# A change to a kernel

A Trainium2 kernel in Tile. Each change is traced through the code before it is run; then its result is given, and at the end why.

## The inputs

From the reference program:

~~~python
D_MODEL = 1024
BATCH = 1
SEQ = 1024
DEPTH = 2
GRID_W = 64
CTX_LEN = 256
N_EVEN = (DEPTH + 1) // 2
N_ODD = DEPTH // 2
EPS = 1e-6
CHUNK = 64
Q_BLOCK = 128
ROPE_THETA = 10000.0
MLSTM_HEADS = 4
MLSTM_DH = 128
MLSTM_W = MLSTM_HEADS * MLSTM_DH
HYENA_W = 512
HYENA_ORDER = 2
HYENA_SHORT = 3
HYENA_EMB = 33
HYENA_BANDS = (HYENA_EMB - 1) // 2
HYENA_FFN = 64
HYENA_NFILT = HYENA_ORDER * 2 * HYENA_W
HYENA_FAST_DECAY = 0.3
HYENA_SLOW_DECAY = 1.5
HYENA_TARGET = 1e-2
GDN_HEADS = 4
GDN_DK = 128
GDN_DV = 128
GDN_CONV = 3
MLA_HEADS = 4
MLA_NOPE = 128
MLA_ROPE = 64
MLA_QK = MLA_NOPE + MLA_ROPE
MLA_V = 128
MLA_Q_RANK = 384
MLA_KV_RANK = 256
D_FF = ((8 * D_MODEL // 3 + 127) // 128) * 128
FFN_CONV = 3
EVEN_LAYOUT = (('mq', MLSTM_W), ('mk', MLSTM_W), ('mv', MLSTM_W), ('mo', MLSTM_W),
               ('mi', 2 * MLSTM_HEADS), ('mf', 2 * MLSTM_HEADS), ('hy', (HYENA_ORDER + 1) * HYENA_W))
EVEN_CTX_STATE = ('mk', 'mv', 'mi', 'mf')
F32 = jnp.float32
~~~

The reference program's inputs, by name, type and shape:

~~~text
x: float32 [1, 1024, 1024]
c: float32 [1, 1024]
ctx: float32 [1, 256, 1024]
c_ctx: float32 [1024]
mod_w: float32 [2, 1024, 6144]
mod_b: float32 [2, 6144]
a_w_in: float32 [1, 1024, 3600]
a_i_bias: float32 [1, 8]
a_f_bias: float32 [1, 8]
a_norm_g: float32 [1, 512]
b_conv_w: float32 [1, 3, 1536]
b_conv_b: float32 [1, 1536]
b_f_w1: float32 [1, 33, 64]
b_f_b1: float32 [1, 64]
b_f_w2: float32 [1, 64, 64]
b_f_b2: float32 [1, 64]
b_f_w3: float32 [1, 64, 64]
b_f_b3: float32 [1, 64]
b_f_w4: float32 [1, 64, 2048]
b_f_freq: float32 [1, 64]
b_d: float32 [1, 2, 512]
ab_w_out: float32 [1, 1024, 1024]
cd_w_in: float32 [1, 1024, 2768]
c_conv_w: float32 [1, 3, 1536]
c_conv_b: float32 [1, 1536]
c_a_log: float32 [1, 2, 4]
c_dt_bias: float32 [1, 2, 4]
c_norm_g: float32 [1, 128]
d_q_norm_g: float32 [1, 384]
d_w_q_up: float32 [1, 384, 768]
d_kv_norm_g: float32 [1, 256]
d_w_kv_up: float32 [1, 256, 1024]
d_qn_g: float32 [1, 192]
d_kn_g: float32 [1, 192]
cd_w_out: float32 [1, 1024, 1024]
ffn_w_up: float32 [2, 1024, 5632]
ffn_conv_w: float32 [2, 3, 5632]
ffn_conv_b: float32 [2, 5632]
ffn_w_down: float32 [2, 2816, 1024]
~~~

## The kernel

This version passes the check below. Parts that the changes do not touch are left out, as marked.

~~~python
from contextlib import ExitStack
import concourse.bass as bass
import concourse.tile as tile
from concourse import mybir
from concourse._compat import with_exitstack
F32 = mybir.dt.float32
F32R = mybir.dt.float32r
I32 = mybir.dt.int32
BF16 = mybir.dt.bfloat16
ACTF = mybir.ActivationFunctionType
ALU = mybir.AluOpType
AX = mybir.AxisListType
PSUM = bass.MemoryType.PSUM
D = 1024
KT = 8
LAT = 1024
CTX = 256
TP = LAT + CTX + 2
C0 = LAT + 1
DFF = 2816
NF = DFF // 128
EPS = 1e-6
LAT_CH = [(0, 512), (512, 512)]
ALL_CH = LAT_CH + [(LAT, CTX + 2)]
class State:
    pass
# ... lines 27 to 42 stand in the diff
    with tc.tile_pool(name=f"mw{layer}", bufs=3, reuse_waits="tile") as wp, \
            tc.tile_pool(name=f"mo{layer}", bufs=1, reuse_waits="tile") as op, \
            tc.tile_pool(name=f"mp{layer}", bufs=1, space=PSUM, reuse_waits="tile") as pp, \
            tc.tile_pool(name=f"mq{layer}", bufs=2, space=PSUM, reuse_waits="tile") as pq:
        for gr in range(3):
            ps = pp.tile([128, 512], F32, tag="mp", name="mp")
            for k in range(KT):
                w = wp.tile([128, 2048], F32, tag="mw", name="mw")
                nc.sync.dma_start(out=w, in_=g.ap["mod_w"][layer, gr, k])
                for c in range(4):
                    nc.tensor.matmul(ps[32 * c:32 * c + 32, :], g.sc[:, k, :], w[:, 512 * c:512 * c + 512],
                                     start=(k == 0), stop=(k == KT - 1), tile_position=(0, 32 * c))
            sb = op.tile([128, 512], F32, tag="mo", name="mo")
            nc.scalar.activation(out=sb, in_=ps, func=ACTF.Copy)
            for b in range(4):
# ... lines 58 to 67 left out
def emit_norm(g, layer, x, which, hhi, hlo, with_ctx):
# ... lines 69 to 71 left out
    with tc.tile_pool(name="nq", bufs=2, reuse_waits="tile") as qp, \
            tc.tile_pool(name="ns", bufs=2, reuse_waits="tile") as sp, \
            tc.tile_pool(name="nps", bufs=2, space=PSUM, reuse_waits="tile") as pp, \
# ... lines 75 to 80 left out
        for c0, n, s in chunks:
            nb = n // 128
            ss = pp.tile([128, 4], F32, tag="nss", name="nss")
            sqs = []
            for k in range(KT):
                sq = qp.tile([128, 512], F32, tag=f"nq{k}", name="nq", bufs=1)
                nc.scalar.activation(out=sq[:, :n], in_=x[:, k, c0:c0 + n], func=ACTF.Square)
                sqs.append(sq)
            for b in range(nb):
                for k in range(KT):
                    nc.tensor.matmul(ss[:, b:b + 1], sqs[k][:, 128 * b:128 * b + 128], g.ones[:, 0:1],
# ... lines 92 to 107 left out
def load_w(g, pool, rawp, src, tag):
# ... lines 109 to 111 left out
    hi = pool.tile([128, 1024], F32R, tag=tag + "h", name=tag + "h")
    lo = pool.tile([128, 1024], F32R, tag=tag + "l", name=tag + "l")
# ... lines 114 to 135 left out
def emit_ffn(g, layer, x, h, with_ctx):
# ... lines 137 to 141 left out
    with tc.tile_pool(name=f"fr{layer}", bufs=2, reuse_waits="tile") as rawp, \
            tc.tile_pool(name=f"fw{layer}", bufs=2, reuse_waits="tile") as wp, \
            tc.tile_pool(name=f"fc{layer}", bufs=1, reuse_waits="tile") as cp, \
# ... lines 145 to 148 left out
        for f in range(NF):
# ... lines 150 to 157 left out
            gate, up = cv
# ... lines 159 to 180 left out
def emit_filters(g):
    nc, tc = g.nc, g.tc
    ap = g.ap
    with ExitStack() as es:
        cp = es.enter_context(tc.tile_pool(name="flc", bufs=1, reuse_waits="tile"))
        rp = es.enter_context(tc.tile_pool(name="flr", bufs=2, reuse_waits="tile"))
# ... lines 187 to 203 left out
        with tc.tile_pool(name="flp", bufs=2, space=PSUM, reuse_waits="tile") as pp:
            for i in range(3):
                ps = pp.tile([64, 1536], F32, tag="flp", name="flp")
                src = featT if i == 0 else hdn
# ... lines 208 to 218 left out
        pp = es.enter_context(tc.tile_pool(name="flq", bufs=8, space=PSUM, reuse_waits="tile"))
# ... lines 220 to 227 left out
        for o in range(2):
            for s in range(2):
# ... lines 230 to 232 left out
                order = list(range(1, nt)) + [0]
                l1r = None
                for ti, t in enumerate(order):
                    if s == 0:
                        q0 = 512 * (t % 2) + t // 2
                        hs = hdn[:, q0:q0 + 509:4]
                    else:
                        hs = hdn[:, LAT + 128 * t:LAT + 128 * t + 128]
# ... lines 241 to 308 left out
def emit_hyena(g):
    nc, tc = g.nc, g.tc
    ap = g.ap
    with ExitStack() as es:
# ... lines 313 to 323 left out
        def bank():
            return pp.tile([128, 512], F32, tag="hyp", name="hyp")
        for hf in range(2):
# ... lines 327 to 333 left out
            for o in range(2):
                wh = cp.tile([128, 2, 4, 2, 256], F32R, tag="wh", name="wh")
                wl = cp.tile([128, 2, 4, 2, 256], F32R, tag="wl", name="wl")
                for jt in range(2):
# ... lines 338 to 360 left out
                    U = rp.tile([128, 4, 2, 256], F32, tag="U", name="U")
# ... lines 362 to 376 left out
                    W = t2.rearrange("p a b c -> p (a b) c")
# ... lines 378 to 398 left out
                else:
                    for cb in range(2):
                        cs = slice(128 * cb, 128 * cb + 128)
# ... lines 402 to 432 left out
        def bank():
            return pp.tile([128, 512], F32, tag="hcp", name="hcp")
        tt = nc.vector.tensor_tensor
# ... lines 436 to 485 left out
def transposes(g, ps, srcs):
    for i, (src, dst) in enumerate(srcs):
        g.nc.tensor.transpose(dst, src, g.ident[:src.shape[0], :src.shape[0]])
# ... lines 489 to 497 left out
def emit_even_in(g, h, m):
# ... lines 499 to 501 left out
    with ExitStack() as es:
        pp = es.enter_context(tc.tile_pool(name="eip", bufs=2, space=PSUM, reuse_waits="tile"))
        pt = es.enter_context(tc.tile_pool(name="eit", bufs=2, space=PSUM, reuse_waits="tile"))
        with tc.tile_pool(name="evw", bufs=1, reuse_waits="tile") as vp:
# ... lines 506 to 528 left out
        for j in range(25):
# ... lines 530 to 534 left out
            elif j < 9:
                dst = (m.kT if j < 5 else m.qT)[:, (j - 1) % 4]
                for a, b, n in ((0, 0, LAT), (LAT, C0, CTX)):
                    nc.scalar.activation(out=dst[:, a:a + n], in_=ps[:, b:b + n], func=ACTF.Copy,
                                         scale=(128 ** -0.5 if j < 5 else 1.0))
# ... lines 540 to 544 left out
            elif j < 21:
# ... lines 546 to 549 left out
                src = [co[:, 512 * (t % 2) + t // 2:512 * (t % 2) + t // 2 + 509:4] for t in range(8)] + \
# ... lines 551 to 566 left out
def emit_mlstm(g, m):
    nc, tc = g.nc, g.tc
    ap = g.ap
    tt = nc.vector.tensor_tensor
    ts = nc.vector.tensor_scalar
    act = nc.scalar.activation
    NC = 10
    with ExitStack() as es:
# ... lines 575 to 579 left out
        ts(maskf, tri, 1.0, 1e30, op0=ALU.subtract, op1=ALU.mult)
# ... lines 581 to 587 left out
        tt(out=selt, in0=selc[:, 0], in1=selc[:, 1], op=ALU.add)
# ... lines 589 to 610 left out
        with tc.tile_pool(name="mlq", bufs=2, space=PSUM, reuse_waits="tile") as pq, \
# ... lines 612 to 631 left out
            for i in range(NC):
                for d in range(2):
# ... lines 634 to 636 left out
                    last = 128 * c + (127 if d == 0 else 0)
# ... lines 638 to 668 left out
        wk = es.enter_context(tc.tile_pool(name="mlw", bufs=2, reuse_waits="tile"))
        hs = B([128, NC, 4, 128], "hs")
# ... lines 671 to 674 left out
        seen = set()
        for i in range(NC):
            for d in range(2):
                c = orders[d][i]
                cs = slice(128 * c, 128 * c + 128)
# ... lines 680 to 685 left out
                Dm = wk.tile([128, 4, 128], F32, tag="Dm", name="Dm")
                for hh in range(4):
                    act(out=Dm[:, hh], in_=R[:, hh], func=ACTF.Exp, bias=cv[:, c, d, hh:hh + 1])
                S = pS.tile([128, 4, 128], F32, tag="S", name="S")
# ... lines 690 to 742 left out
                ss = wk.tile([128, 4], F32, tag="ss", name="ss")
                junk = wk.tile([128, 128], F32, tag="junk", name="junk")
                for hh in range(4):
                    act(out=junk, in_=hs[:, c, hh], func=ACTF.Square, accum_out=ss[:, hh:hh + 1])
                rs = wk.tile([128, 4], F32, tag="rs", name="rs")
# ... lines 748 to 753 left out
                mo = wk.tile([128, 4, 128], F32, tag="mmo", name="mmo")
# ... lines 755 to 758 left out
def emit_out(g, layer, x, wname, with_ctx):
# ... lines 760 to 763 left out
    with tc.tile_pool(name="oum", bufs=1, reuse_waits="tile") as mp, tc.tile_pool(name="our", bufs=2, reuse_waits="tile") as rawp, \
            tc.tile_pool(name="ouw", bufs=2, reuse_waits="tile") as wp, tc.tile_pool(name="oup", bufs=4, space=PSUM, reuse_waits="tile") as pp:
# ... lines 766 to 779 left out
def emit_even(g):
# ... lines 781 to 783 left out
    with ExitStack() as es:
        hs = ExitStack()
        hp = hs.enter_context(tc.tile_pool(name="evh", bufs=1, side="right", reuse_waits="tile"))
        hh = hp.tile([128, KT, TP], F32R, name="hh0")
        hl = hp.tile([128, KT, TP], F32R, name="hl0")
        with tc.tile_pool(name="evx", bufs=1, reuse_waits="tile") as xp:
# ... lines 790 to 807 left out
def log1p_small(nc, pool, out, e, shape, tag):
    tt = nc.vector.tensor_tensor
    ts = nc.vector.tensor_scalar
# ... lines 811 to 813 left out
    ts(z, e, 2.0, None, op0=ALU.add)
    nc.vector.reciprocal(out=z, in_=z)
    tt(out=z, in0=e, in1=z, op=ALU.mult)
    tt(out=w, in0=z, in1=z, op=ALU.mult)
# ... lines 818 to 821 left out
    ts(out, q, 2.0, None, op0=ALU.mult)
def emit_odd_in(g, h, m):
    nc, tc = g.nc, g.tc
    ap = g.ap
    with ExitStack() as es:
        pp = es.enter_context(tc.tile_pool(name="oip", bufs=2, space=PSUM, reuse_waits="tile"))
# ... lines 828 to 833 left out
        def norm_tok(src, n, scale):
            ss = op.tile([128, 10], F32, tag="oss", name="oss")
            rs = op.tile([128, 10], F32, tag="ors", name="ors")
            junk = op.tile([128, 128], F32, tag="ojk", name="ojk")
            for c in range(n):
                nc.scalar.activation(out=junk, in_=src(c), func=ACTF.Square, accum_out=ss[:, c:c + 1])
            nc.vector.tensor_scalar(ss[:, :n], ss[:, :n], EPS, None, op0=ALU.add)
            rsqrt_newton(nc, op, rs[:, :n], ss[:, :n], [128, n], f"on{n}")
            for c in range(n):
                nc.vector.tensor_scalar(src(c), src(c), rs[:, c:c + 1], scale, op0=ALU.mult, op1=ALU.mult)
        for j in range(23):
            lat = 9 <= j < 20
            w = load_w(g, wp, rawp, ap["c_w"][j], "cw")
            ps = pp.tile([128, 1536], F32, tag="oip", name="oip")
            dense(g, ps, w, h, LAT_CH if lat else ALL_CH)
# ... lines 849 to 851 left out
            elif j < 13:
                n = LAT if lat else TP
                nch = 8 if lat else 10
# ... lines 855 to 860 left out
                for b in range(0, nch, 4):
# ... lines 862 to 864 left out
                    nc.scalar.activation(out=qt[:, b:b + nb], in_=pst[:, :nb], func=ACTF.Copy)
                if kind == 1:
                    nc.sync.dma_start(out=g.vtd[:, :, hh].rearrange("c p d -> p c d"), in_=qt)
                    continue
                src = lambda c: qt[:, c]
                norm_tok(src, nch, 1.0 if kind == 0 else 128 ** -0.5)
# ... lines 871 to 873 left out
                for b in range(0, nch, 4):
                    nb = min(4, nch - b)
                    pst = pt.tile([128, 4, 128], F32, tag="oit", name="oit")
                    transposes(g, pst, [(src(b + q), pst[:, q]) for q in range(nb)])
                    nc.scalar.activation(out=dT[:, hh, 128 * b:128 * (b + nb)], in_=pst[:, :nb], func=ACTF.Copy)
            elif j < 17:
                so = op.tile([128, LAT], F32, tag="oco", name="ogo", bufs=2)
                nc.scalar.activation(out=so, in_=ps[:, :LAT], func=ACTF.Silu)
                nc.sync.dma_start(out=g.ggd[:, j - 13], in_=so)
            elif j < 20:
                so = op.tile([128, LAT], F32, tag="oco", name="ogo", bufs=2)
                nc.scalar.activation(out=so, in_=ps[:, :LAT], func=ACTF.Copy)
                nc.sync.dma_start(out=g.lqd[:, j - 17], in_=so)
            else:
                np_ = 128 if j < 22 else 64
                dst = g.lkvd[:, j - 20] if j < 22 else g.lkrd
                so = op.tile([128, TP], F32, tag="oco", name="olo", bufs=2)
# ... lines 891 to 906 stand in the diff
    tt = nc.vector.tensor_tensor
    ts = nc.vector.tensor_scalar
    stt = nc.vector.scalar_tensor_tensor
    act = nc.scalar.activation
    mm = nc.tensor.matmul
    NC = 10
    v4 = lambda t: t.rearrange("p n (a b) -> p n a b", b=4)
    with ExitStack() as es:
        cp = es.enter_context(tc.tile_pool(name="gdc", bufs=1, reuse_waits="tile"))
        B = lambda shape, name, dt=F32: cp.tile(shape, dt, name=name)
        mask = B([128, 2, 128], "gmask", BF16)
        idb = B([128, 128], "gidb", BF16)
        nc.vector.tensor_copy(idb, g.ident)
        gm = B([128, 4, 32], "gm")
        nc.sync.dma_start(out=gm, in_=ap["gmask"])
# ... lines 922 to 924 left out
        ngg = B([128, 1], "ngg")
        nc.sync.dma_start(out=ngg, in_=ap["c_ng"])
# ... lines 927 to 929 left out
        ngc, eg, neg, kdw, egl = [B([128, NC, 8], "gq" + str(i)) for i in range(5)]
        pos = {c: i for i, c in enumerate(sum(GDN_GROUPS, []))}
        with tc.tile_pool(name="gdt", bufs=1, reuse_waits="tile") as tp, \
                tc.tile_pool(name="gdq", bufs=2, space=PSUM, reuse_waits="tile") as pq:
            T = lambda shape, name, dt=F32: tp.tile(shape, dt, name=name)
# ... lines 935 to 941 left out
            ts(maskf, tri, 1.0, 1e30, op0=ALU.subtract, op1=ALU.mult)
            nc.vector.tensor_copy(mask, maskf)
            selt = T([64, 4], "gselt")
            nc.vector.tensor_reduce(
                out=selt, in_=g.ident[0:64, 0:64].rearrange("p (a q b) -> p b a q", a=2, b=4)[:, :, :, 0:3],
                op=ALU.add, axis=AX.XY)
            nc.vector.tensor_copy(sel, selt[:, :, None].to_broadcast([64, 4, 128]))
# ... lines 949 to 956 left out
            act(out=e, in_=e, func=ACTF.Exp, scale=-1.0)
            log1p_small(nc, tp, sp, e, [128, NC, 8], "gl")
            stt(out=sp, in0=gcol[:, :, 32:40], scalar=0.0, in1=sp, op0=ALU.max, op1=ALU.add)
            stt(out=lv, in0=v4(sp), scalar=-1.0, in1=v4(ea[:, None, :].to_broadcast([128, NC, 8])),
                op0=ALU.mult, op1=ALU.mult)
            pb = pq.tile([128, 2, NC, 2, 4], F32, tag="gdq", name="gpb")
            for d in range(2):
                mm(pb[:, 0, :, d], tri[:, d], lv[:, :, d], start=True, stop=True)
            mm(pb[:, 1], g.ones, lv, start=True, stop=True)
            gc = T([128, NC, 8], "ggc")
            act(out=v4(gc), in_=pb[:, 0], func=ACTF.Copy)
            act(out=v4(egl), in_=pb[:, 1], func=ACTF.Copy)
            ts(ngc, gc, -1.0, None, op0=ALU.mult)
            tt(out=kdw, in0=egl, in1=gc, op=ALU.subtract)
            act(out=kdw, in_=kdw, func=ACTF.Exp)
            act(out=egl, in_=egl, func=ACTF.Exp)
            act(out=eg, in_=gc, func=ACTF.Exp)
            ts(neg, eg, -1.0, None, op0=ALU.mult)
            part = T([128, NC, 8], "gpart", BF16)
            for q in range(3):
                nc.vector.tensor_copy(part, gc)
                nc.vector.tensor_copy(lq[:, :, :, q], v4(part))
                if q < 2:
                    tt(out=v4(gc), in0=v4(gc), in1=lq[:, :, :, q], op=ALU.subtract)
            for c in range(NC):
# ... lines 982 to 988 stand in the diff
        sk = es.enter_context(tc.tile_pool(name="gdk", bufs=2, reuse_waits="tile"))
        pp = es.enter_context(tc.tile_pool(name="gdp", bufs=8, space=PSUM, reuse_waits="tile"))
        def bank(n=128):
# ... lines 992 to 1003 stand in the diff
                Dm = []
                for d in range(2):
                    R = bank()
                    mm(R, idb, mask[:, d, None, :].to_broadcast([128, 4, 128]), start=True, stop=False)
                    for hh in range(4):
                        mm(R[:, hh], sel[32 * d:32 * d + 12, hh], gr[32 * d:32 * d + 12, cs], start=False, stop=(hh == 3))
                    D = wk.tile([128, 4, 128], F32, tag=f"gD{d}", name="gD")
# ... lines 1011 to 1022 stand in the diff
                        mm(Q[:, hh], m.kT[:, hh, cs], m.qT[:, hh, cs], start=True, stop=True)
                    for d in range(2):
# ... lines 1025 to 1031 stand in the diff
            if n < 16:
                nc.gpsimd.memset(bt, 0.0)
                nc.gpsimd.memset(Ad, 0.0)
            p0 = pos[cl[0]]
            for d in range(2):
                nc.gpsimd.tensor_copy(bt[:, 16 * d:16 * d + n].rearrange("p (c h) -> p c h", h=4),
# ... lines 1038 to 1056 stand in the diff
            tt(out=AX_, in0=AX_, in1=BX.rearrange("p b s -> p s b")[:, :, :, None].to_broadcast([128, 16, 2, 16]), op=ALU.mult)
            nc.gpsimd.memset(TX, 0.0)
            for bl in range(2):
                nc.vector.tensor_copy(fl4(TX)[:, 16 * bl:16 * bl + 496:33], BX[:, bl])
            for s in range(1, 16):
                o = pd[:, :, :s, :s]
# ... lines 1063 to 1070 stand in the diff
            Ut = W([128, 2, 16, 32], "Ut")
            for d in range(2):
                tt(out=Lt[:, d, 0:n].rearrange("p m (b k) -> p m b k", b=2),
                   in0=Td[:, :, 16 * d:16 * d + n].rearrange("p k m -> p m k")[:, :, None, :].to_broadcast([128, n, 2, 16]),
                   in1=gm[:, 1].rearrange("p (b k) -> p b k", b=2)[:, None].to_broadcast([128, n, 2, 16]), op=ALU.mult)
                nc.vector.transpose(out=flat(Ut[:, d, 0:n]), in_=flat(Lt[:, d, 0:n]))
            Tm = [Lt[:, 0], Ut[:, 1]]
# ... lines 1078 to 1084 stand in the diff
                U = bank(32)
                for i in range(n):
                    for q in range(4):
                        mm(U[q4(q), i], Ao[q4(q), d, i], Tm[d][q4(q), i], start=True, stop=True, tile_position=(32 * q, 32 * q))
                act(out=Us[:, d, 0:n], in_=U[:, 0:n], func=ACTF.Copy)
                yield 1
            for d in range(2):
                Z = bank(32)
                for i in range(n):
                    for q in range(4):
                        mm(Z[q4(q), i], Us[q4(q), d, i], Vm[d][q4(q), i], start=True, stop=True, tile_position=(32 * q, 32 * q))
                tt(out=Vm[d][:, 0:n], in0=Vm[d][:, 0:n], in1=Z[:, 0:n], op=ALU.subtract)
                nc.vector.transpose(out=flat(Tm[d][:, 0:n]), in_=flat(Vm[d][:, 0:n]))
                for q in range(4):
                    act(out=Vf[q4(q), d, 0:n, q4(q)], in_=Vm[d][q4(q), 0:n], func=ACTF.Copy)
                yield 1
            Us = W([128, 2, 16, 32], "Us")
            pairs = [((0, 1), (2, 3)), ((3, 2), (1, 0))]
            for d in range(2):
# ... lines 1104 to 1110 stand in the diff
            T2 = W([128, 16, 64], "tm")
            for d in range(2):
                Z = bank(32)
                for a, b in pairs[d]:
                    for i in range(n):
                        mm(Z[q4(a), i], Us[q4(b), d, i], Vm[d][q4(b), i], start=True, stop=True, tile_position=(32 * b, 32 * a))
                    ts(Vf[q4(a), d, 0:n, q4(b)], Z[q4(a), 0:n], -1.0, None, op0=ALU.mult)
                a, b = pairs[d][0]
                ra = slice(64 * d, 64 * d + 64)
                nc.gpsimd.memset(T2[ra, 0:n], 0.0)
                Zt = bank(32)
                for i in range(n):
                    mm(Zt[q4(b), i], Vm[d][q4(b), i], Us[q4(b), d, i], start=True, stop=True, tile_position=(32 * b, 32 * b))
                loc = lambda q: q4(q % 2)
                ts(T2[q4(b), 0:n, loc(a)], Zt[q4(b), 0:n], -1.0, None, op0=ALU.mult)
                for q in (a, b):
                    nc.gpsimd.tensor_copy(T2[q4(q), 0:n, loc(q)], Tm[d][q4(q), 0:n])
                yield 1
            U2 = W([128, 16, 64], "Ac")
            for d in range(2):
                ra, rb = slice(64 * d, 64 * d + 64), slice(64 - 64 * d, 128 - 64 * d)
# ... lines 1132 to 1138 stand in the diff
                    Z = bank(64)
                    for i in range(8):
                        mm(Z[ra, i], U2[rb, j + i], Vf[rb, d, j + i, rb], start=True, stop=True, tile_position=(64 - 64 * d, 64 * d))
                    ts(Vf[ra, d, j:j + 8, rb], Z[ra], -1.0, None, op0=ALU.mult)
# ... lines 1143 to 1149 stand in the diff
            def fetch(c):
                k = sk.tile([128, 4, 128], F32, tag=f"k{d}", name="k")
                nc.sync.dma_start(out=k, in_=g.ktd[c])
# ... lines 1153 to 1260 stand in the diff
    tt = nc.vector.tensor_tensor
    ts = nc.vector.tensor_scalar
    stt = nc.vector.scalar_tensor_tensor
    act = nc.scalar.activation
    with ExitStack() as es:
        cp = es.enter_context(tc.tile_pool(name="mac", bufs=1, reuse_waits="tile"))
        B = lambda shape, name, dt=F32: cp.tile(shape, dt, name=name)
        qtok = B([128, 8, 4, 128], "qtok")
        qrt = B([128, 8, 4, 64], "qrt")
        ktok = B([128, 10, 4, 128], "mktok")
        krt = B([128, 10, 4, 64], "krt")
        vtok = B([128, 10, 4, 128], "mvtok")
        gn = B([128, 2], "mgn")
        nc.sync.dma_start(out=gn, in_=ap["d_gn"])
        with tc.tile_pool(name="map", bufs=1, reuse_waits="tile") as tp, tc.tile_pool(name="maw", bufs=2, reuse_waits="tile") as wk, \
                tc.tile_pool(name="maq", bufs=2, space=PSUM, reuse_waits="tile") as pq, tc.tile_pool(name="mar", bufs=2, space=PSUM, reuse_waits="tile") as pr:
            T = lambda shape, name, dt=F32, tag=None: tp.tile(shape, dt, name=name, tag=tag or name)
# ... lines 1278 to 1280 left out
            for i in range(2):
                nc.sync.dma_start(out=gr[:, i], in_=ap["d_gr"][i:i + 1, :].to_broadcast([128, 64]))
            tabs = T([128, 2, 4, 8, 32], "rtab")
            for i in range(2):
                for t, (f, hf) in enumerate(((0, 0), (1, 1), (1, 0), (0, 1))):
                    tt(out=tabs[:, i, t], in0=cs_[:, f],
                       in1=gr[:, i, None, 32 * hf:32 * hf + 32].to_broadcast([128, 8, 32]), op=ALU.mult)
            gl = T([128, 5], "mgl")
            nc.sync.dma_start(out=gl, in_=ap["d_gl"])
            def latent(src, kt, n, nch, g0, nm):
                x = T([128, kt, n], nm + "x", F32, "latx")
                nc.sync.dma_start(out=x, in_=src)
                hi = T([128, kt, n], nm + "h", F32R, "lath")
                lo = T([128, kt, n], nm + "l", F32R, "latl")
                ss = pr.tile([128, 10], F32, tag="mar", name="mss")
                for k in range(kt):
                    sq = T([128, n], nm + "s", F32, "lats")
                    act(out=sq, in_=x[:, k], func=ACTF.Square)
                    for c in range(nch):
                        nc.tensor.matmul(ss[:, c:c + 1], sq[:, 128 * c:128 * c + 128], g.ones[:, 0:1],
# ... lines 1301 to 1304 left out
                ts(a[:, :nch], ss[:, :nch], 1.0 / (128 * kt), EPS, op0=ALU.mult, op1=ALU.add)
                rsqrt_newton(nc, tp, r[:, :nch], a[:, :nch], [128, nch], nm + "n")
                for k in range(kt):
                    act(out=x[:, k], in_=x[:, k], func=ACTF.Copy, scale=gl[:, g0 + k:g0 + k + 1])
                    split(nc, x[:, k], hi[:, k], lo[:, k])
                return hi, lo, r
            def weights(src, kt, n, nm):
                raw = T([128, kt, n], nm + "r", F32, "wtr")
                nc.sync.dma_start(out=raw, in_=src)
                hi = T([128, kt, n], nm + "h", F32R, "wth")
                lo = T([128, kt, n], nm + "l", F32R, "wtl")
# ... lines 1316 to 1318 left out
                a = wk.tile([128, 4, 32], F32, tag="ra", name="ra")
                b = wk.tile([128, 4, 32], F32, tag="rb", name="rb")
# ... lines 1321 to 1327 left out
            for c in range(8):
# ... lines 1329 to 1337 left out
                ss = wk.tile([128, 2, 4], F32, tag="mss2", name="mss2")
# ... lines 1339 to 1343 left out
                rs = wk.tile([128, 4], F32, tag="mrs2", name="mrs2")
# ... lines 1345 to 1354 left out
            for c in range(10):
# ... lines 1356 to 1358 left out
                sk = wk.tile([128, 64], F32, tag="msk", name="msk")
# ... lines 1360 to 1377 left out
                ss = wk.tile([128, 2, 4], F32, tag="mss2", name="mss2")
# ... lines 1379 to 1381 left out
                rs = wk.tile([128, 4], F32, tag="mrs2", name="mrs2")
# ... lines 1383 to 1386 left out
        wk = es.enter_context(tc.tile_pool(name="mav", bufs=2, reuse_waits="tile"))
        pS = es.enter_context(tc.tile_pool(name="maS", bufs=2, space=PSUM, reuse_waits="tile"))
# ... lines 1389 to 1391 left out
        def prep_k(hh):
# ... lines 1393 to 1399 left out
            for b in range(0, 10, 4):
# ... lines 1401 to 1409 left out
                kd = wk.tile([128, 4, 2, 64], F32, tag="kd2", name="kd2", bufs=1)
# ... lines 1411 to 1436 left out
        def scores(kk, qq, q):
            qs = slice(128 * q, 128 * q + 128)
            S = pS.tile([128, 1536], F32, tag="maS", name="maS")
# ... lines 1440 to 1446 left out
        def softmax(S):
            mx = wk.tile([128, 1], F32, tag="mx", name="mx")
            nc.vector.tensor_reduce(out=mx, in_=S[:, :NK], op=ALU.max, axis=AX.X, negate=True)
            sm = wk.tile([128, 1], F32, tag="sm", name="sm")
# ... lines 1451 to 1458 left out
        def pv(hh, qp):
# ... lines 1460 to 1463 left out
            mo = wk.tile([128, 256], F32, tag="mao", name="mao")
            act(out=mo, in_=po, func=ACTF.Copy)
            nc.sync.dma_start(out=g.mixd[:, 4 + hh, 256 * qp:256 * qp + 256], in_=mo)
        for n, (hh, qp, q) in enumerate(units):
# ... lines 1468 to 1501 left out
def make_state(ctx, tc, ap):
# ... lines 1503 to 1511 left out
    g.sc = cp.tile([128, KT, 32], F32, name="sc")
# ... lines 1513 to 1529 left out
    g.ggd = dp.tile([128, 4, LAT], F32, name="ggd")
# ... lines 1531 to 1533 left out
    g.mixd = dp.tile([128, KT, LAT + CTX], F32, name="mixd")
    g.ktd = dp.tile([10, 128, 4, 128], F32, name="ktd")
    g.vtd = dp.tile([10, 128, 4, 128], F32, name="vtd")
    g.od = dp.tile([8, 128, 4, 128], F32, name="od")
# ... lines 1538 to 1554 left out
    with tc.tile_pool(name="hf0", bufs=1, reuse_waits="tile") as hp:
        hh = hp.tile([128, KT, TP], F32R, name="hh1")
# ... lines 1557 to 1566 left out
def layer_one(g, ctx, out, upto):
    nc, tc = g.nc, g.tc
    emit_mods(g, 1)
    with ExitStack() as es:
        hs = ExitStack()
        hp = hs.enter_context(tc.tile_pool(name="odh", bufs=1, side="right", reuse_waits="tile"))
        hh = hp.tile([128, KT, TP], F32R, name="hh2")
        hl = hp.tile([128, KT, TP], F32R, name="hl2")
        with tc.tile_pool(name="odx", bufs=1, reuse_waits="tile") as xp:
# ... lines 1576 to 1587 left out
    with tc.tile_pool(name="hf1", bufs=1, reuse_waits="tile") as hp:
        hh = hp.tile([128, KT, LAT], F32R, name="hh3")
# ... lines 1590 to 1598 left out
def _hilo(a):
    import numpy as np
    a = np.asarray(a, np.float32)
    hi = _round12(a)
    return np.stack([hi, a - hi])
def _constants():
# ... lines 1605 to 1628 left out
    gm = np.zeros((128, 4, 32), f4)
# ... lines 1630 to 1639 left out
    col = np.tile(np.arange(64), 16).astype(f4)
# ... lines 1641 to 1647 left out
    cs = np.stack([np.cos(ang), np.sin(ang)])
    f = cs.reshape(2, 2, 128, 4, 256).transpose(2, 0, 3, 1, 4)
    c["dft"] = _hilo(f)
    gi = (cs / 1024.0).reshape(2, 256, 4, 2, 128).transpose(4, 0, 2, 3, 1)
# ... lines 1652 to 1654 left out
    cs = np.stack([np.cos(ang), np.sin(ang)])
# ... lines 1656 to 1686 left out
    gates = np.zeros((D, 128), f4)
# ... lines 1688 to 1700 left out
    gates = np.zeros((D, 128), f4)
# ... lines 1702 to 1718 left out
    wk = p["d_w_kv_up"][0].reshape(256, 4, 256)
    wk = np.concatenate([wk[:, :, :128].reshape(256, 512), wk[:, :, 128:].reshape(256, 512)], 1)
# ... lines 1721 to 1739 left out
~~~

## The check

Each version is built for the chip and then run in the instruction-level simulator with its race detector on. The run must end, and the outputs must be finite and agree with the reference within bounds. A version can fail by a data race, a semaphore race, a deadlock, NaN or inf, wrong values, a read of memory that it has not written, or a refusal by the build. The simulator fills memory that was never written with NaN and refuses most reads of bytes that still belong to an earlier tile. Tile gives a tile its slot at its first write; tiles of one tag take their slots in the order in which the code first writes them, while other ready work may be reordered; a deadlock over slots is found when the kernel is built. The race detector takes semaphore waits and drains, with what follows from them, as order. Queue order serves between TensorE's matmuls and transposes, except in the row-tile case below; on another engine it does not order a compute instruction's write after an earlier compute instruction's read, whatever the distance. It also counts as data races, when nothing orders them, two engines on one PSUM bank and 32-partition quadrant, reads included; two matmuls from different row tiles of one tiling mode into one bank and quadrant; and two Pool instructions in which different Q7 cores both read or both write the same 16 partitions, the cores being counted from each operand's start partition. A wait on an engine's compute instruction covers its earlier compute instructions. Most reads of SBUF or PSUM bytes last written under another tensor's name are refused, padding included.

## Change 1, to the kernel above

~~~diff
--- before.py
+++ after.py
@@ -27,16 +27,24 @@
 def split(nc, src, hi, lo):
     nc.scalar.activation(out=hi, in_=src, func=ACTF.Copy)
     nc.vector.tensor_tensor(out=lo, in0=src, in1=hi.bitcast(F32), op=ALU.subtract)
-def rsqrt_newton(nc, pool, out, a, shape, tag):
+def rsqrt_steps(nc, pool, out, a, shape, tag):
     t = pool.tile(shape, F32, tag=tag + "t", name=tag + "t")
     nh = pool.tile(shape, F32, tag=tag + "n", name=tag + "n")
     nc.vector.tensor_scalar(out.bitcast(I32), a.bitcast(I32), 1, None, op0=ALU.logical_shift_right)
+    nc.vector.tensor_scalar(nh, a, -0.5, None, op0=ALU.mult)
+    yield 1
     nc.vector.tensor_scalar(out.bitcast(I32), out.bitcast(I32), -1, 0x5F3759DF, op0=ALU.mult, op1=ALU.add)
-    nc.vector.tensor_scalar(nh, a, -0.5, None, op0=ALU.mult)
+    yield 1
     for _ in range(4):
         nc.vector.tensor_tensor(out=t, in0=out, in1=out, op=ALU.mult)
+        yield 1
         nc.vector.tensor_tensor(out=t, in0=t, in1=nh, op=ALU.mult)
+        yield 1
         nc.vector.scalar_tensor_tensor(out=out, in0=t, scalar=1.5, in1=out, op0=ALU.add, op1=ALU.mult)
+        yield 1
+def rsqrt_newton(nc, pool, out, a, shape, tag):
+    for _ in rsqrt_steps(nc, pool, out, a, shape, tag):
+        pass
 def emit_mods(g, layer):
     nc, tc = g.nc, g.tc
     mt = g.modT[layer]
@@ -891,16 +899,20 @@
                 nc.scalar.activation(out=so[:np_, :], in_=ps[:np_, :TP], func=ACTF.Copy)
                 for a, b, n in segs:
                     nc.sync.dma_start(out=dst[:, a:a + n], in_=so[:np_, b:b + n])
-GDN_REUSE = {(3, 0): (0, 0), (3, 1): (6, 1), (4, 0): (1, 0), (4, 1): (7, 1)}
+GDN_REUSE = {(3, 0): (0, 0), (4, 1): (7, 1)}
 GDN_GROUPS = [[8, 9, 0, 7], [1, 6, 2, 5], [3, 4]]
 SCAN_ORDER = [[8, 9] + list(range(8)), [9, 8] + list(range(7, -1, -1))]
-def weave(main, filler, per=1):
-    live = True
-    for _ in main:
-        for _ in range(per):
-            if live:
-                live = next(filler, None) is not None
-    return live
+def weave(main, filler, rate):
+    credit = 0.0
+    for w in main:
+        credit += w * rate
+        while credit >= 1.0:
+            credit -= 1.0
+            if next(filler, None) is None:
+                credit = -1e9
+def drain(gen):
+    for _ in gen:
+        pass
 def emit_gdn(g, m):
     nc, tc = g.nc, g.tc
     ap = g.ap
@@ -982,7 +994,7 @@
                 pr = pq.tile([64, 128], F32, tag="gdq", name="gpr")
                 nc.tensor.transpose(pr, l64[:, c], g.ident)
                 act(out=gr[:, 128 * c:128 * c + 128], in_=pr, func=ACTF.Copy)
-        ap_ = es.enter_context(tc.tile_pool(name="gdA", bufs=1, reuse_waits="tile"))
+        ap_ = es.enter_context(tc.tile_pool(name="gdA", bufs=2, reuse_waits="tile"))
         vp = es.enter_context(tc.tile_pool(name="gdV", bufs=1, reuse_waits="tile"))
         tp = es.enter_context(tc.tile_pool(name="gdT", bufs=1, reuse_waits="tile"))
         wk = es.enter_context(tc.tile_pool(name="gdw", bufs=1, reuse_waits="tile"))
@@ -992,12 +1004,10 @@
             return pp.tile([128, 512], F32, tag="pb", name="pb").rearrange("p (a b) -> p a b", b=n)
         V, AT = {}, {}
         q4 = lambda q: slice(32 * q, 32 * q + 32)
-        def pre(gi):
+        As, Vs = {}, {}
+        def pre_a(gi):
             cl = GDN_GROUPS[gi]
-            n = 4 * len(cl)
-            A = ap_.tile([128, 2, 16, 128], F32, tag="A", name="A")
-            Vf = vp.tile([128, 2, n, 128], F32, tag=f"V{gi}", name="V")
-            nc.gpsimd.memset(Vf[:, :, 0:n], 0.0)
+            A = As[gi] = ap_.tile([128, 16, 128], F32, tag="A", name="A")
             for ci, c in enumerate(cl):
                 cs = slice(128 * c, 128 * c + 128)
                 hs = slice(4 * ci, 4 * ci + 4)
@@ -1011,12 +1021,10 @@
                     for hh in range(4):
                         act(out=D[:, hh], in_=R[:, hh], func=ACTF.Exp, bias=ngc[:, c, 4 * d + hh:4 * d + hh + 1])
                     Dm.append(D)
+                yield 1
                 K = bank()
                 for hh in range(4):
                     mm(K[:, hh], m.kT[:, hh, cs], m.kT[:, hh, cs], start=True, stop=True)
-                for d in range(2):
-                    tt(out=A[:, d, hs], in0=K, in1=Dm[d], op=ALU.mult)
-                yield 1
                 if c < 8:
                     Q = bank()
                     for hh in range(4):
@@ -1025,7 +1033,15 @@
                         s_ = GDN_REUSE.get((c, d), (c, d))
                         AT[c, d] = tp.tile([128, 4, 128], F32, tag=f"AT{s_[0]}{s_[1]}", name="AT")
                         tt(out=AT[c, d], in0=Q, in1=Dm[d], op=ALU.mult)
-                    yield 1
+                tt(out=Dm[0], in0=Dm[0], in1=Dm[1], op=ALU.add)
+                tt(out=A[:, hs], in0=K, in1=Dm[0], op=ALU.mult)
+                yield 1.5
+        def pre_b(gi):
+            cl = GDN_GROUPS[gi]
+            n = 4 * len(cl)
+            A = As[gi]
+            Vf = vp.tile([128, 2, n, 128], F32, tag=f"V{gi}", name="V")
+            nc.gpsimd.memset(Vf[:, :, 0:n], 0.0)
             W = lambda shape, tag: wk.tile(shape, F32, tag=tag, name=tag)
             bt = W([128, 32], "bt")
             Ad = W([128, 16, 32], "Ad")
@@ -1038,19 +1054,19 @@
                                       bg[:, p0:p0 + len(cl), 4 * d:4 * d + 4])
             BX = W([128, 2, 16], "BX")
             nc.vector.transpose(out=BX.rearrange("p a b -> p (a b)"), in_=bt)
-            Ac = W([128, 2, 16, 32], "Ac")
+            Ac = W([128, 16, 32], "Ac")
             for q in range(4):
-                act(out=Ac[q4(q), :, 0:n], in_=A[q4(q), :, 0:n, q4(q)], func=ACTF.Copy)
+                act(out=Ac[q4(q), 0:n], in_=A[q4(q), 0:n, q4(q)], func=ACTF.Copy)
             flat = lambda t: t.rearrange("p a b -> p (a b)")
             tm = W([128, 2, 16, 32], "tm")
-            nc.vector.transpose(out=flat(tm[:, 1, 0:n]), in_=flat(Ac[:, 1, 0:n]))
-            for d, src in ((0, Ac[:, 0, 0:n]), (1, tm[:, 1, 0:n])):
+            nc.vector.transpose(out=flat(tm[:, 1, 0:n]), in_=flat(Ac[:, 0:n]))
+            for d, src in ((0, Ac[:, 0:n]), (1, tm[:, 1, 0:n])):
                 tt(out=tm[:, d, 0:n], in0=src, in1=gm[:, 0, None, :].to_broadcast([128, n, 32]), op=ALU.mult)
                 tt(out=Ad[:, :, 16 * d:16 * d + n].rearrange("p k m -> p m k"), in0=tm[:, d, 0:n, 0:16],
                    in1=tm[:, d, 0:n, 16:32], op=ALU.add)
             yield 1
-            AX_ = W([128, 16, 2, 16], "AX")
-            TX = W([128, 16, 2, 16], "TX")
+            ATX = W([128, 2, 16, 2, 16], "Us")
+            AX_, TX = ATX[:, 0], ATX[:, 1]
             pd = W([128, 2, 15, 15], "pd")
             fl4 = lambda t: t.rearrange("p a b c -> p (a b c)")
             nc.vector.transpose(out=fl4(AX_), in_=flat(Ad))
@@ -1063,8 +1079,7 @@
                 tt(out=o, in0=AX_[:, s, :, None, 0:s].to_broadcast([128, 2, s, s]),
                    in1=TX[:, 0:s, :, 0:s].rearrange("p k b j -> p b k j"), op=ALU.mult)
                 nc.vector.tensor_reduce(out=TX[:, 0:s, :, s].rearrange("p k b -> p b k"), in_=o, op=ALU.add, axis=AX.X)
-                if s % 5 == 0:
-                    yield 1
+                yield 0.4 + 0.001 * s * s
             Td = W([128, 16, 32], "Ad")
             nc.vector.transpose(out=flat(Td), in_=fl4(TX))
             Lt = W([128, 2, 16, 32], "Lt")
@@ -1078,7 +1093,7 @@
             Vm = [Ut[:, 0], Lt[:, 1]]
             Ao = W([128, 2, 16, 32], "tm")
             for d in range(2):
-                tt(out=Ao[:, d, 0:n], in0=Ac[:, d, 0:n], in1=gm[:, 2 + d, None, :].to_broadcast([128, n, 32]), op=ALU.mult)
+                tt(out=Ao[:, d, 0:n], in0=Ac[:, 0:n], in1=gm[:, 2 + d, None, :].to_broadcast([128, n, 32]), op=ALU.mult)
             yield 1
             Us = W([128, 2, 16, 32], "Us")
             for d in range(2):
@@ -1104,7 +1119,7 @@
                 U = bank(32)
                 for a, b in pairs[d]:
                     for i in range(n):
-                        mm(U[q4(b), i], A[q4(a), d, i, q4(b)], Tm[d][q4(a), i], start=True, stop=True,
+                        mm(U[q4(b), i], A[q4(a), i, q4(b)], Tm[d][q4(a), i], start=True, stop=True,
                            tile_position=(32 * a, 32 * b))
                     act(out=Us[q4(b), d, 0:n], in_=U[q4(b), 0:n], func=ACTF.Copy)
                 yield 1
@@ -1132,7 +1147,7 @@
                 for j in range(0, n, 8):
                     U = bank(64)
                     for i in range(8):
-                        mm(U[rb, i], A[ra, d, j + i, rb], T2[ra, j + i], start=True, stop=True, tile_position=(64 * d, 64 - 64 * d))
+                        mm(U[rb, i], A[ra, j + i, rb], T2[ra, j + i], start=True, stop=True, tile_position=(64 * d, 64 - 64 * d))
                     act(out=U2[rb, j:j + 8], in_=U[rb], func=ACTF.Copy)
                 yield 1
                 for j in range(0, n, 8):
@@ -1143,7 +1158,7 @@
                 for ci, c in enumerate(cl):
                     V[c, d] = Vf[:, d, 4 * ci:4 * ci + 4]
                 yield 1
-        seen = set()
+        sums = {}
         def scan(d):
             S = None
             order = SCAN_ORDER[d]
@@ -1153,108 +1168,124 @@
                 v = sk.tile([128, 4, 128], F32, tag=f"v{d}", name="v")
                 nc.sync.dma_start(out=v, in_=g.vtd[c])
                 return k, v
-            nxt = fetch(order[0])
+            col = lambda t, c, hh: t[:, c, 4 * d + hh:4 * d + hh + 1]
+            def weigh(c, k):
+                for hh in range(4):
+                    act(out=k[:, hh], in_=k[:, hh], func=ACTF.Copy, scale=col(kdw, c, hh))
+                return k
+            k, v = fetch(order[0])
+            kd = weigh(order[0], k)
             for i in range(NC):
                 c = order[i]
                 cs = slice(128 * c, 128 * c + 128)
-                k, v = nxt
+                lat = c < 8
                 if i + 1 < NC:
-                    nxt = fetch(order[i + 1])
-                col = lambda t, hh: t[:, c, 4 * d + hh:4 * d + hh + 1]
-                lat = c < 8
-                last = lat and c in seen
-                if last:
-                    prev = wk.tile([128, 4, 128], F32, tag="prv", name="prv")
-                    nc.sync.dma_start(out=prev, in_=g.od[c])
-                    gg = wk.tile([128, 4, 128], F32, tag="ggl", name="ggl")
-                    nc.sync.dma_start(out=gg, in_=g.ggd[:, :, cs])
-                kd = None
-                if i < NC - 1:
-                    kd = wk.tile([128, 4, 128], F32, tag=f"kd{d}", name="kd")
-                    for hh in range(4):
-                        act(out=kd[:, hh], in_=k[:, hh], func=ACTF.Copy, scale=col(kdw, hh))
+                    kn, vnx = fetch(order[i + 1])
                 if S is not None:
                     kS = bank()
                     for hh in range(4):
                         mm(kS[:, hh], m.kT[:, hh, cs], S[:, hh], start=True, stop=True)
-                    r = wk.tile([128, 4, 128], F32, tag=f"r{d}", name="r")
                     for hh in range(4):
-                        stt(out=r[:, hh], in0=kS[:, hh], scalar=col(neg, hh), in1=v[:, hh], op0=ALU.mult, op1=ALU.add)
-                else:
-                    r = v
+                        stt(out=v[:, hh], in0=kS[:, hh], scalar=col(neg, c, hh), in1=v[:, hh], op0=ALU.mult, op1=ALU.add)
+                yield 1
+                vn = bank()
+                for hh in range(4):
+                    mm(vn[:, hh], V[c, d][:, hh], v[:, hh], start=True, stop=True)
+                vs = wk.tile([128, 4, 128], F32, tag=f"vs{d}", name="vs")
+                act(out=vs, in_=vn, func=ACTF.Copy)
                 if lat:
                     qS = bank()
                     for hh in range(4):
                         mm(qS[:, hh], m.qT[:, hh, cs], S[:, hh], start=True, stop=True)
-                    oi = wk.tile([128, 4, 128], F32, tag=f"oi{d}", name="oi")
-                    for hh in range(4):
-                        act(out=oi[:, hh], in_=qS[:, hh], func=ACTF.Copy, scale=col(eg, hh))
-                yield 1
-                vn = bank()
-                for hh in range(4):
-                    mm(vn[:, hh], V[c, d][:, hh], r[:, hh], start=True, stop=True)
-                vs = wk.tile([128, 4, 128], F32, tag=f"vs{d}", name="vs")
-                act(out=vs, in_=vn, func=ACTF.Copy)
                 yield 1
                 if i < NC - 1:
                     up = bank()
                     for hh in range(4):
                         mm(up[:, hh], kd[:, hh], vs[:, hh], start=True, stop=True)
-                    Sn = sk.tile([128, 4, 128], F32, tag=f"S{d}", name="S")
                     if S is None:
-                        nc.vector.tensor_copy(Sn, up)
+                        S = wk.tile([128, 4, 128], F32, tag=f"S{d}", name="S")
+                        nc.vector.tensor_copy(S, up)
                     else:
                         for hh in range(4):
-                            stt(out=Sn[:, hh], in0=S[:, hh], scalar=col(egl, hh), in1=up[:, hh], op0=ALU.mult, op1=ALU.add)
-                    S = Sn
-                if not lat:
-                    yield 2
-                    continue
-                oa = bank()
+                            stt(out=S[:, hh], in0=S[:, hh], scalar=col(egl, c, hh), in1=up[:, hh], op0=ALU.mult, op1=ALU.add)
+                if lat:
+                    oa = bank()
+                    for hh in range(4):
+                        mm(oa[:, hh], AT[c, d][:, hh], vs[:, hh], start=True, stop=True)
+                    oi = wk.tile([128, 4, 128], F32, tag=f"oi{d}", name="oi")
+                    for hh in range(4):
+                        act(out=oi[:, hh], in_=qS[:, hh], func=ACTF.Copy, scale=col(eg, c, hh))
+                    tt(out=oi, in0=oa, in1=oi, op=ALU.add)
+                    if i < 6:
+                        nc.sync.dma_start(out=g.od[c], in_=oi)
+                    else:
+                        nc.gpsimd.tensor_tensor(out=sums[i][:, d], in0=sums[i][:, d], in1=oi, op=ALU.add)
+                if i < NC - 1:
+                    k, v = kn, vnx
+                    if i < NC - 2:
+                        kd = weigh(order[i + 1], k)
+                yield 2
+        sc = [scan(0), scan(1)]
+        gates = []
+        def step(i):
+            if i >= 5 and i < NC - 1:
+                sm = sums[i + 1] = wk.tile([128, 2, 4, 128], F32, tag=("Lt", "Ut", "Us", "tm")[i - 5], name="sm")
+                for d in range(2):
+                    nc.sync.dma_start(out=sm[:, d], in_=g.od[SCAN_ORDER[d][i + 1]])
+            for _ in range(3):
+                for d in range(2):
+                    next(sc[d])
+                    yield 1
+        def scans(lo, hi):
+            for i in range(lo, hi):
+                yield from step(i)
+        def finish(i):
+            sm = sums[i]
+            ss = wk.tile([128, 8], F32, tag="gss", name="gss")
+            rs = wk.tile([128, 8], F32, tag="grs", name="grs")
+            junk = wk.tile([128, 128], F32, tag="gjk", name="gjk")
+            for d in range(2):
                 for hh in range(4):
-                    mm(oa[:, hh], AT[c, d][:, hh], vs[:, hh], start=True, stop=True)
-                tt(out=oi, in0=oa, in1=oi, op=ALU.add)
-                if not last:
-                    seen.add(c)
-                    nc.sync.dma_start(out=g.od[c], in_=oi)
-                    yield 2
-                    continue
-                tt(out=oi, in0=prev, in1=oi, op=ALU.add)
-                ss = wk.tile([128, 4], F32, tag="gss", name="gss")
-                rs = wk.tile([128, 4], F32, tag="grs", name="grs")
-                junk = wk.tile([128, 128], F32, tag="gjk", name="gjk")
-                for hh in range(4):
-                    act(out=junk, in_=oi[:, hh], func=ACTF.Square, accum_out=ss[:, hh:hh + 1])
-                yield 2
-                ts(ss, ss, 1.0 / 128, EPS, op0=ALU.mult, op1=ALU.add)
-                rsqrt_newton(nc, wk, rs, ss, [128, 4], "grq")
-                tt(out=oi, in0=oi, in1=rs[:, :, None].to_broadcast([128, 4, 128]), op=ALU.mult)
+                    act(out=junk, in_=sm[:, d, hh], func=ACTF.Square, accum_out=ss[:, 4 * d + hh:4 * d + hh + 1])
+                yield 1
+            ts(ss, ss, 1.0 / 128, EPS, op0=ALU.mult, op1=ALU.add)
+            yield from rsqrt_steps(nc, wk, rs, ss, [128, 8], "grq")
+            for d in range(2):
+                c = SCAN_ORDER[d][i]
+                cs = slice(128 * c, 128 * c + 128)
+                tt(out=sm[:, d], in0=sm[:, d], in1=rs[:, 4 * d:4 * d + 4, None].to_broadcast([128, 4, 128]), op=ALU.mult)
+                yield 1
                 oT = bank()
-                transposes(g, oT, [(oi[:, hh], oT[:, hh]) for hh in range(4)])
-                mo = prev
-                stt(out=mo, in0=oT, scalar=ngg, in1=gg, op0=ALU.mult, op1=ALU.mult)
-                nc.sync.dma_start(out=g.mixd[:, 0:4, cs], in_=mo)
-        sc = [scan(0), scan(1)]
-        def scans(steps):
-            left = [steps, steps]
-            while any(left):
-                for d in range(2):
-                    if left[d]:
-                        r = next(sc[d], None)
-                        if r is None:
-                            left[d] = 0
-                        elif r == 2:
-                            left[d] -= 1
-                        yield 1
-        for _ in pre(0):
-            pass
-        for gi, steps in ((1, 3), (2, 2)):
-            f = scans(steps)
-            weave(pre(gi), f)
-            for _ in f:
-                pass
-        for _ in scans(NC):
-            pass
+                transposes(g, oT, [(sm[:, d, hh], oT[:, hh]) for hh in range(4)])
+                yield 1
+                gt = gates[c // 4][:, :, c % 4]
+                stt(out=gt, in0=oT, scalar=ngg, in1=gt, op0=ALU.mult, op1=ALU.mult)
+                nc.sync.dma_start(out=g.mixd[:, 0:4, cs], in_=gt)
+                yield 1
+        def chain(*gens):
+            for x in gens:
+                yield from x
+        drain(pre_a(0))
+        f = pre_a(1)
+        weave(pre_b(0), f, 0.25)
+        drain(f)
+        f = chain(scans(0, 3), pre_a(2))
+        weave(pre_b(1), f, 0.6)
+        drain(f)
+        f = scans(3, 5)
+        weave(pre_b(2), f, 0.35)
+        drain(f)
+        for q in range(2):
+            gt = ap_.tile([128, 4, 4, 128], F32, tag="A", name="gt")
+            nc.sync.dma_start(out=gt, in_=g.ggd[:, :, 512 * q:512 * q + 512])
+            gates.append(gt)
+        drain(scans(5, 7))
+        f = finish(6)
+        for i in range(7, NC):
+            weave(step(i), f, 4)
+            drain(f)
+            f = finish(i)
+        drain(f)
 def emit_mla(g):
     nc, tc = g.nc, g.tc
     ap = g.ap
~~~

### Trace

1. The hunks, in order.
- `rsqrt_steps`: the same DVE ops as a generator, with `nh` computed earlier.
- `GDN_REUSE` drops `(3, 1)` and `(4, 0)`; `weave` takes a rate; `drain` is new.
- Pool `gdA` goes to `bufs=2`; tag `A` shrinks to [128,16,128].
- `pre_a`/`pre_b` split; `A = K*(Dm[0]+Dm[1])`; `Ac` loses its `d` axis.
- `ATX` under tag `Us` replaces tags `AX` and `TX`.
- The matmuls read `A` without `d`.
- `scan`: `k`, `v` and `S` are updated in place; `qS` (tag `pb`) is read later; `sums` on tags Lt, Ut, Us, tm; a Pool add.
- `step`, `finish`, `gates` on tag `A`; a new driver.

2. `rsqrt_steps`: `nh` reads only `a`, and every caller passes `out` distinct from `a`. The values are unchanged.

3. Does the merged `A` still give each direction its values? `Dm[d]` is exp of `R`, which starts from `mask` = (tri−1)·1e30, so each is zero outside its triangle. Off the diagonal the sum equals the live direction. The block reads `A[q4(a), i, q4(b)]` with pairs (0,1),(2,3) for d=0 and (3,2),(1,0) for d=1, and `A[ra, j+i, rb]`, lie wholly in one triangle. The diagonal 32-blocks go through `gm[:, 0]` and `gm[:, 2 + d]`. For d=1 the transpose brings the lower triangle up, and the same mask applies. The build of `gm` is left out. The loop `o = pd[:, :, :s, :s]` uses `AX_[:, s, :, None, 0:s]`, only columns below s, so the doubled diagonal is not consumed there. `Dm[0]` is overwritten after the `AT[c, 0]` product has read it, in program order.

4. Tag `Us` with `wk` bufs=1: `ATX` is [128,2,16,2,16], 4096 B, equal to `Us`. Its last reader is `transpose(out=flat(Td), in_=fl4(TX))`, before the first `Us` write. `AX_` is fully written by the transpose and `TX` by `memset(TX, 0.0)`. The next group's `ATX` follows the last `Us` matmul of the previous `pre_b`.

5. Tag `A`, two slots: As[0], As[1], As[2], gates[0], gates[1]. As[2] is written in `pre_a(2)`, after `pre_b(0)` has ended. gates[0] needs As[1] released (`pre_b(1)` done) and gates[1] needs As[2] released (`pre_b(2)` done). Both hold at the point of emission. For group 2, n=8, and only `A[:, 0:8]` is written and read. The gate DMA copies [128,4,512] into [128,4,4,128], with the same count and order. `gates[c // 4][:, :, c % 4]` is head × tokens 128c to 128c+128, matching `oT`.

6. AT reuse. `chain(scans(0, 3), pre_a(2))` emits steps 0 to 2 first. Step 2 has d=0 on c=0 and d=1 on c=7, and `oa` reads `AT[0,0]` and `AT[7,1]`. `(3,0)` then reuses tag AT00 and `(4,1)` reuses AT71, both already read. The dropped entries add tags AT31 and AT40.

7. Is `V` ready for each step? `scans(0,3)` uses c=8,9,0 and 9,8,7, all group 0. `scans(3,5)` uses c=1,2 and 6,5, group 1. Step 5 uses c=3 and c=4, after `pre_b(2)`.

8. The stale `kd`? Before the loop `kd = weigh(order[0], k)`. At the end of trip i ≤ 7, `kd` is weighed for order[i+1]. Trip 8 uses the `kd` weighed at trip 7, and trip 9 skips `up`. Tags `k{d}`/`v{d}` have two slots. The fetch at trip i needs tile i−1 released, and its last reads (`up`, `vn` of trip i−1) are already emitted. Each trip has three yields, and `step` calls `next` three times per direction, so 30 calls meet 30 yields with no StopIteration.

9. In-place `S`. `qS` reads `S` in the second phase, and the `stt` that updates `S` is in the third, so `qS` sees the old state as before. `lat` is first true at i=2, when `S` exists. `v` in place replaces `r` element for element.

10. `od` and `sums`. d=0 writes od[0..3] at i=2..5, and d=1 writes od[7,6,5,4]. `step(5)` loads `sums[6]` from `g.od[SCAN_ORDER[d][6]]` at its very start, before any `next`. SCAN_ORDER[0] = [8,9,0,1,2,3,4,5,6,7], so index 6 is c=4. SCAN_ORDER[1] = [9,8,7,6,5,4,3,2,1,0], so index 6 is c=3.

11. Who writes od[4] and od[3]? `nc.sync.dma_start(out=g.od[c], in_=oi)` under `if i < 6`. c=4 occurs for d=1 at i=5 and for d=0 at i=6, where no write happens. c=3 occurs for d=0 at i=5 and for d=1 at i=6. Both writes sit in the third phase of trip 5, after the second `yield 1`.

12. Where does the scan stand when `step(5)` begins? Steps 0 to 4 made 15 `next` calls per direction, so each generator is paused at the `yield 2` of trip 4. Trip 5 has emitted nothing. The load `nc.sync.dma_start(out=sm[:, d], in_=g.od[...])` is therefore traced before the stores to od[4] and od[3]. Tile derives dependencies from program order, so the later stores are ordered after this read rather than before it.

13. Does an earlier part write `g.od`? The only printed writer is the scan store. Among the left-out lines no writer is shown. `g.od` is a distinct DRAM tile, declared beside `ktd` and `vtd`, and the old code read it only under `c in seen`. That guard is gone, and od[3] and od[4] are unwritten at the read.

14. The later loads. `step(6)` loads od[5] (written by d=1 at i=4) and od[2] (d=0 at i=4). `step(7)` loads od[6] and od[1] (i=3), and `step(8)` loads od[7] and od[0] (i=2). All three are sound. Only the first prefetch is one trip early.

15. What follows the read? If a DMA read of unwritten DRAM is refused, the run ends there. If it returns the NaN fill, `sums[6]` is NaN. The Pool add at i=6 keeps it NaN, `finish(6)` squares it into `ss`, and `gt` for c=4 and c=3 is stored to `mixd`. The Trainium skill does not say which check fires first for a DRAM source. The stated behaviour for never-written memory is a NaN fill, while refusal is tied to bytes of an earlier tile. The NaN would already sit in `sm` after the copy.

16. Earlier faults? PSUM `pb` has eight slots. `qS` lives across one yield, and `pre_b` banks are mostly consumed before their yield. `K` and `Q` close within a phase, so at most a few banks are live at once. The `sums` tags are free after `pre_b(2)`. The Pool add is SBUF only, with all operands at partition 0, and the four `sums` tiles are distinct. Space: AT +4 KiB, `A` unchanged at 16 KiB; prv, ggl, kd, r, AX, TX and two S slots go, so the total falls.

17. Weighing. Steps 4 to 9 and 16 close on printed lines. The load of od[4] and od[3] in `step(5)` precedes their only writers on every schedule, so this fault is certain. It is first met as a read of DRAM never written under `od`, with NaN in `mixd` as the consequence if the read is let through. The version is expected to fail on that unwritten read.

Verdict before the run: it reads memory that it has not written, or goes out of bounds (chance of passing: 3 in 100).

### Result

The version produced NaN or inf.

~~~text
NonfiniteError: od_90 has 65536 nan elements, 100%
~~~

## Trying a fix

Steps 12 and 13 found it: `step(5)` loads `od[4]` and `od[3]` before trip 5 emits their only stores. One `g.od[c]` block holds 128·4·128 = 65536 elements, the message's count at 100% NaN. The loads must follow the trip's last `next`.

~~~diff
--- before.py
+++ after.py
@@ -1229,12 +1229,12 @@
         gates = []
         def step(i):
+            for _ in range(3):
+                for d in range(2):
+                    next(sc[d])
+                    yield 1
             if i >= 5 and i < NC - 1:
                 sm = sums[i + 1] = wk.tile([128, 2, 4, 128], F32, tag=("Lt", "Ut", "Us", "tm")[i - 5], name="sm")
                 for d in range(2):
                     nc.sync.dma_start(out=sm[:, d], in_=g.od[SCAN_ORDER[d][i + 1]])
-            for _ in range(3):
-                for d in range(2):
-                    next(sc[d])
-                    yield 1
         def scans(lo, hi):
             for i in range(lo, hi):
~~~

Both stores of trip 5 now precede the loads into `sums[6]`, so Tile orders the reads after them. `drain` and `weave` exhaust `step`, so each load is still emitted before the next trip's Pool add. Tags, tile counts and space stay the same. The remaining risk is a later fault in `finish` or in the `gates` path that the NaN stop may have hidden. Chance of passing: 85 in 100.

The patched version passed the check.

The pass confirms that loading after trip 5's stores ends the NaN, and that no later fault in `finish` or the `gates` path fails the check; the patched version was not run on a chip. The patch cures the fault. It also moves the loads in `step(6)`, `step(7)` and `step(8)`, which step 14 shows were sound, so for these the move was not needed. No other printed load needs mending.

## Why change 1 failed

The deciding rule comes from how Tile takes dependencies from program order: a load traced before a store is not made to wait for it. The old code was protected by `last = lat and c in seen`, which allowed the reload of a block only after its first store had been emitted. On a chip (not run) the load would fetch stale DRAM, and `mixd` would be wrong for c=3 and c=4.

The trace in hindsight. Steps 10 to 12 decided it and hold: the load of od[4] and od[3] in `step(5)` precedes their trip-5 stores. Step 17 and the verdict named the right load but the wrong kind of failure: the run reported NaN, not a read of unwritten memory.

The doubt in step 15 is settled: the read was not refused as unwritten, and the message names `od`, not `mixd`. Step 13 rested on left-out lines for the lack of another writer; 100% NaN bears it out for the block reported. Step 3 rested on the unprinted build of `gm`; the patched version keeps the merged `A` and passes. The trace named no second fault, and the run of the patched version showed none.

To carry over. When a DRAM reload is moved earlier as a prefetch around generator-driven loops, count the `next` calls to find where each generator stands. Then check that every block loaded, the first prefetch above all, was stored earlier in trace order.
